# A change to a kernel

A Trainium2 kernel in raw Bass. Each change is traced through the code before it is run; then its result is given, and at the end why.

## The inputs

From the reference program:

~~~python
D_MODEL = 1024
BATCH = 1
SEQ = 512
DEPTH = 2
GRID_W = 64
CTX_LEN = 256
CONV_W = 512
CONV_K = 31
CONV_GROUPS = 8
RWKV_W = D_MODEL - CONV_W
HEAD = 64
N_HEADS = RWKV_W // HEAD
DECAY_RANK = 64
ICLR_RANK = 64
GATE_RANK = 160
SHIFT_K = 3
CONV_IN = 2 * CONV_W
RWKV_IN = 3 * RWKV_W + DECAY_RANK + ICLR_RANK + GATE_RANK
IN_COLS = CONV_IN + RWKV_IN
D_FF = -(-8 * D_MODEL // (3 * 256)) * 256
RMS_EPS = 1e-6
LN_EPS = 1e-5
GN_EPS = 64e-5
DECAY_SCALE = 0.606531
DEPTH_2 = 1
HEAD_DIM = 64
GQA_HEADS = 8
GQA_KV_HEADS = 2
GQA_GROUP = GQA_HEADS // GQA_KV_HEADS
DIFF_HEADS = 4
DIFF_V_DIM = 2 * HEAD_DIM
MIX_WIDTH = GQA_HEADS * HEAD_DIM + DIFF_HEADS * DIFF_V_DIM
A_Q_COLS = GQA_HEADS * HEAD_DIM
A_KV_COLS = GQA_KV_HEADS * HEAD_DIM
B_QK_COLS = DIFF_HEADS * 2 * HEAD_DIM
B_V_COLS = DIFF_HEADS * DIFF_V_DIM
QKV_COLS = A_Q_COLS + 2 * A_KV_COLS + 2 * B_QK_COLS + B_V_COLS
Q_BLOCK = 128
ROPE_THETA = 10000.0
N_EXPERTS = 32
TOP_K = 4
D_FF_2 = D_MODEL
SWIGLU_LIMIT = 7.0
def setup_inputs(seed=0):
    out = dict(first_inputs(seed))
    for name, value in second_inputs(seed + 1).items():
        if name != "x":
            out[name + "_2"] = value
    return out
def setup_inputs(seed=0):
    import zlib
    import numpy as np
    out = dict(_drawn_inputs(seed))
    spreads = {}
    factors = {'norm1_g': 3.325,
     'norm2_g': 4.054,
     'conv_b': 4.714,
     'cnorm_g': 6.199,
     'cnorm_b': 6.209,
     'decay_up': 3.767,
     'gn_g': 7.01,
     'gn_b': 6.611,
     'g_attn_2': 4.298,
     'gqa_q_norm_2': 8.0,
     'gqa_k_norm_2': 8.0,
     'diff_lambda_2': 2.799,
     'diff_subln_2': 3.944,
     'b_router_2': 17.981,
     'b_in_2': 8.0,
     'b_out_2': 25.687,
     'g_ffn_2': 2.785}
    for name, (base, spread) in spreads.items():
        noise = np.random.default_rng([zlib.crc32(name.encode()), seed]).standard_normal(out[name].shape)
        drawn = base * np.exp(spread * noise) if base else spread * noise
        out[name] = __import__('jax').numpy.asarray(drawn.astype(out[name].dtype))
    for name, factor in factors.items():
        out[name] = (out[name] * factor).astype(out[name].dtype)
    return out
~~~

## The kernel

This version passes the check below. Parts that the changes do not touch are left out, as marked.

~~~python
import numpy as np
from contextlib import ExitStack, contextmanager
import concourse.bass as bass
from concourse import mybir
F32 = mybir.dt.float32
U32, I32, F32R = mybir.dt.uint32, mybir.dt.int32, mybir.dt.float32r
ALU = mybir.AluOpType
ACT = mybir.ActivationFunctionType
AX_X = mybir.AxisListType.X
P = 128
DM = 1024
KT = DM // P
SEQ, CTX = 512, 256
GRID_W, GRID_R = 64, 8
GAP = 15
XO = CTX + GAP
W = XO + SEQ
# ... lines 18 to 27 left out
TK, TQ = KEYS // P, SEQ // P
NE, TOPK, CAP = 32, 4, P
# ... lines 30 to 86 left out
class Counts:
# ... lines 88 to 91 left out
    def next(self, sem, more=1):
        self.seen[sem] = self.seen.get(sem, 0) + more
        return self.value(sem, self.seen[sem])
    def skip(self, sem, more=1):
        self.seen[sem] = self.seen.get(sem, 0) + more
# ... lines 97 to 112 left out
        for sem in set(self.seen) | set(per):
# ... lines 114 to 116 left out
class Results:
# ... lines 118 to 124 left out
    def place(self, owner):
        j = self.pair(owner)
        stands = self.last.get(j, (None, 0))
        self.last[j] = (owner, self.n[owner])
        return (j,) + stands
# ... lines 130 to 144 left out
def build(nc, ins, out):
    ctx = ExitStack()
    with ctx:
        def sb(name, cols, parts=P):
            return ctx.enter_context(nc.sbuf_tensor(name, [parts, cols], F32))[:, :]
# ... lines 150 to 153 left out
        def sem(name):
            return ctx.enter_context(nc.semaphore(name))
        xt = sb("xt", KT * W).rearrange("p (k w) -> p k w", k=KT)
        ht, ht_low = (t.rearrange("p (k w) -> p k w", k=KT) for t in sb_split("ht", KT * W))
# ... lines 158 to 176 left out
        act_ff = work[:, 0:FT * (SEQ + CTX)].rearrange("p (k w) -> p k w", k=FT)
# ... lines 178 to 180 left out
        rec = work[:, zoff:zoff + 21 * 512 + 64]
        def wide(i, n=1):
# ... lines 183 to 188 stand in the diff
            assert at[0] <= work.shape[1], at[0]
            return work[:, at[0] - n:at[0]]
# ... lines 191 to 215 left out
        slots_ht = [[t.rearrange("p k w -> p (k w)")[:, SLOT * i:SLOT * i + SLOT] for i in range(2)] for t in (ht, ht_low)]
# ... lines 217 to 228 left out
        expv, rank_j, place = (carve(TQ * TOPK).rearrange("p (t j) -> p t j", t=TQ) for _ in range(3))
# ... lines 230 to 241 left out
        def Cn(name, rows=P):
            o, c = COFF[name]
            return con[0:rows, o:o + c]
# ... lines 245 to 247 left out
        ident = Cn("ident")
        id64 = Cn("id64")
# ... lines 250 to 254 left out
        ready = {o: sem(f"product_ready_{o}") for o in ("dve", "act")}
        freed = {o: sem(f"product_read_{o}") for o in ("dve", "act")}
        dve_chain = sem("dve_chain")
        cond_ready = sem("cond_ready")
        cond_spread = sem("cond_spread")
        modulated = sem("modulated")
# ... lines 261 to 266 stand in the diff
        raw_used = sem("raw_used")
        shifted = sem("shifted")
# ... lines 269 to 376 left out
            turn(r, NE - 1, last=True)
        def xs(t):
# ... lines 379 to 384 stand in the diff
            return t.rearrange("p (c r) -> p r c", r=GRID_R) if layer == 1 else t.rearrange("p (r c) -> p r c", c=GRID_W)
        def natural(t):
            return t.rearrange("p (r c) -> p r c", c=GRID_W)
        def halves(j):
            return psum[:, 2 * j, :], psum[:, 2 * j + 1, 0:CTX]
# ... lines 390 to 413 left out
        spare = xt.rearrange("p k w -> p (k w)")
# ... lines 415 to 437 left out
        def _(sp):
# ... lines 439 to 442 left out
            for s in range(RING):
                sp.dma_start(ring[:, s, :], stream[s]).then_inc(slot_loaded[s], 16)
                if s == 0:
                    for k in range(KT):
                        sp.dma_start(xs(xt[:, k, :]), ins["x_cm"][:, k, :]).then_inc(x_in, 16)
                        sp.dma_start(cs(xt[:, k, :]), ins["ctx_cm"][:, k, :]).then_inc(x_in, 16)
# ... lines 449 to 497 left out
        def _(pool):
# ... lines 499 to 501 left out
            for layer in range(2):
                pool.wait_ge(x_updated, 2 * layer + 1)
# ... lines 504 to 509 left out
            pool.dma_start(cs(xt), ins["ctx2_cm"]).then_inc(ctx2_in, 16)
# ... lines 511 to 535 left out
            def scatter(n):
# ... lines 537 to 541 left out
                pool.indirect_dma_start(sum_rows, tokens_of(n), y_sel, None, compute_op=ALU.add).then_inc(scattered, 16)
# ... lines 543 to 561 left out
        def _(pe):
# ... lines 563 to 567 left out
            def matmul(*args, **kwargs):
                mm = pe.matmul(*args, **kwargs)
                if used_up[0]:
                    mm.then_inc(slot_used, used_up[0])
                    used_up[0] = 0
                return mm
# ... lines 574 to 578 left out
            def product(owner, terms, with_ctx=True, rows=P, used=0, with_x=True):
                j, stands, n_stands = banks.place(owner)
                if stands:
                    pe.wait_ge(freed[stands], n_stands)
                px, pc = halves(j)
                n = len(terms)
                for i, (lhs, rhs) in enumerate(terms):
                    if with_x:
                        mm = matmul(px[0:rows], lhs, xs(rhs), start=(i == 0), stop=(i == n - 1))
                if with_ctx:
                    for i, (lhs, rhs) in enumerate(terms):
                        mm = matmul(pc[0:rows], lhs, cs(rhs), start=(i == 0), stop=(i == n - 1))
                mm.then_inc(ready[owner], 1)
                used_up[0] += used
            def mod_slot(wide):
                wt = take_slot().rearrange("p (k c) -> p k c", k=KT)
                j, stands, n_stands = banks.place("act")
                if stands:
                    pe.wait_ge(freed[stands], n_stands)
# ... lines 598 to 603 left out
            def mod_turn(q, rows):
                pe.wait_ge(freed["act"], row_filled[0])
                j, stands, n_stands = banks.place("act")
                if stands:
                    pe.wait_ge(freed[stands], n_stands)
                for k in range(KT):
                    mm = matmul(psum[:, 2 * j, 2 * k:2 * k + 2], rows[:, q % 2, 128 * k:128 * k + 128], Cn("quarters"), start=True, stop=True)
                mm.then_inc(ready["act"], 1)
            def by_tile(owner, terms, signal, with_ctx=True, used=0):
                j, stands, n_stands = banks.place(owner)
                if stands:
                    pe.wait_ge(freed[stands], n_stands)
                for k, (lhs, rhs) in enumerate(terms):
                    pe.wait_ge(signal, w.next(signal))
                    for f, b in parts(with_ctx):
# ... lines 619 to 626 stand in the diff
                for step, n, h in input_steps(layer):
                    if step == "mod":
# ... lines 629 to 633 left out
                    if step == "key":
                        if h:
                            pe.wait_ge(kk_sq, w.next(kk_sq))
                            product("dve", [(Cn("head_sum"), rs)])
# ... lines 638 to 643 left out
                    if n == 0:
                        by_tile(owner, [(wt[:, k, a:b], ht[:, k, :]) for k in range(KT)], h_ready)
                        continue
                    product(owner, [(wt[:, k, a:b], ht[:, k, :]) for k in range(KT)], rows=b - a,
                            used=int(h == (1 if n < 16 or n >= 20 else 2 if n < 19 else 0)))
            def group_norm(base, with_ctx):
                for t in range(4):
                    product("dve", [(Cn("head_mean"), ht[:, base + t, :])], with_ctx)
                for t in range(4):
                    pe.wait_ge(sq_grp, w.next(sq_grp))
                    product("act", [(Cn("head_mean"), scr[:, t, :])], with_ctx)
            def conv_norm(layer):
                pe.wait_ge(conv_out, layer + 1)
                for t in range(4):
                    if t >= 2:
                        pe.wait_ge(conv_centred, 4 * layer + t - 1)
                    for f, b in parts(layer == 0):
                        mm = matmul(halves(t % 2)[b], Cn("head_mean"), f(ht[:, t, :]), start=True, stop=True)
                    mm.then_inc(conv_mean, 1)
                for t in range(4):
# ... lines 664 to 667 left out
                    for f, b in parts(layer == 0):
# ... lines 669 to 805 left out
            def mix_out(gup, with_ctx):
# ... lines 807 to 810 left out
                for t in range(4):
                    j, stands, n_stands = banks.place("dve")
                    if stands:
                        pe.wait_ge(freed[stands], n_stands)
# ... lines 815 to 834 left out
            def split_product(owner, h, w_low, with_ctx, first):
                j, stands, n_stands = banks.place(owner)
                if stands:
                    pe.wait_ge(freed[stands], n_stands)
                pe.wait_ge(weights_split, w.next(weights_split))
                for k in range(KT):
                    if first:
                        pe.wait_ge(input_split, w.next(input_split))
                    for f, b in parts(with_ctx):
                        dst = halves(j)[b]
# ... lines 845 to 849 left out
            def feed_forward(with_ctx):
                w.skip(h_ready, KT)
# ... lines 852 to 858 left out
                for t in range(4):
                    parts = [take_slot().rearrange("p (k c) -> p k c", k=KT) for _ in range(3)]
                    for h in range(2):
                        j, stands, n_stands = banks.place("dve")
                        if stands:
                            pe.wait_ge(freed[stands], n_stands)
                        px, pc = halves(j)
                        dsts = ((px, CTX, 768), (pc, 0, CTX))[:2 if with_ctx else 1]
                        for dst, a, b in dsts:
                            for k in range(FT):
                                mm = matmul(dst, parts[k // 8][:, k % 8, 128 * h:128 * h + 128], act_ff[:, k, a:b],
# ... lines 870 to 876 left out
            for q in range(2):
                for _ in range(4):
# ... lines 879 to 885 stand in the diff
                pe.wait_ge(state, w.next(state))
                recurrence(lora, layer)
# ... lines 888 to 897 stand in the diff
                if slot < 8:
                    for _ in range(2):
                        mod_slot(cond_wide_2[:, 0])
            def qkv():
                pe.wait_ge(cond_spread, w.next(cond_spread))
                for n, cols in enumerate((256, 256, 128)):
                    wt = take_slot().rearrange("p (k c) -> p k c", k=KT)
                    for t in range(TK):
                        j, stands, n_stands = banks.place("act")
                        if stands:
                            pe.wait_ge(freed[stands], n_stands)
                        c = P * t if t < 2 else XO + P * (t - 2)
                        for k in range(KT):
                            if n == 0 and t == 0:
                                pe.wait_ge(h_ready, w.next(h_ready))
                            mm = matmul(psum[:, 2 * j, 0:cols], ht[:, k, c:c + P], wt[:, k, 0:cols], start=(k == 0), stop=(k == KT - 1))
# ... lines 914 to 916 left out
                for t in range(7):
                    wt = take_slot().rearrange("p (k c) -> p k c", k=KT)
                    for h in range(2):
                        product("act", [(wt[:, k, 128 * h:128 * h + 128], ht[:, k, :]) for k in range(KT)],
                                with_ctx=t in (0, 5, 6), used=h)
                    mods_after(3 + t)
                for t in range(6):
                    pe.wait_ge(head_sq, w.next(head_sq))
                    j, stands, n_stands = banks.place("act")
                    if stands:
                        pe.wait_ge(freed[stands], n_stands)
                    mm = matmul(psum[:, 2 * j, :], Cn("head_mean"), sq_buf[:, t, CTX:KEYS], start=True, stop=True)
                    if t < 2:
                        mm = matmul(psum[:, 2 * j + 1, 0:CTX], Cn("head_mean"), sq_buf[:, t, 0:CTX], start=True, stop=True)
                    mm.then_inc(ready["act"], 1)
                for t in range(14):
                    if t < 6:
                        pe.wait_ge(qk_normed, w.next(qk_normed))
                    j, stands, n_stands = banks.place("dve")
                    if stands:
                        pe.wait_ge(freed[stands], n_stands)
                    src = k_buf[:, t, CTX:KEYS] if t < 2 else q_buf[:, t - 2, :] if t < 10 else k_buf[:, t - 8, CTX:KEYS]
                    matmul(psum[:, 2 * j, :], C2("rot"), src, start=True, stop=True).then_inc(ready["dve"], 1)
            def attention():
                pe.wait_ge(roped, w.next(roped, 14))
                turned = {}
                for step, n in attention_steps():
                    head, qt, maps = GROUPS[n]
                    if step == "scores":
                        for kind, tile, key, r in maps:
                            j, stands, n_stands = banks.place("act")
                            if stands:
                                pe.wait_ge(freed[stands], n_stands)
# ... lines 950 to 953 left out
                    elif step == "turn_over":
                        pe.wait_ge(prob_ready, w.next(prob_ready))
                        j, stands, n_stands = banks.place("act")
                        if stands:
                            pe.wait_ge(freed[stands], n_stands)
# ... lines 959 to 963 left out
                    else:
                        pe.wait_ge(freed["act"], turned[n])
                        j, stands, n_stands = banks.place("act")
                        if stands:
                            pe.wait_ge(freed[stands], n_stands)
# ... lines 969 to 974 left out
                for t in range(4):
                    pe.wait_ge(head_sq, w.next(head_sq))
                    j, stands, n_stands = banks.place("act")
                    if stands:
                        pe.wait_ge(freed[stands], n_stands)
                    matmul(psum[:, 2 * j, :], Cn("mean_dm"), q_buf[:, t, :], start=True, stop=True).then_inc(ready["act"], 1)
            def routing():
                misc = take_slot()
                for t in range(TQ):
                    j, stands, n_stands = banks.place("dve")
                    if stands:
                        pe.wait_ge(freed[stands], n_stands)
# ... lines 987 to 992 left out
                for t in range(TQ):
                    j, stands, n_stands = banks.place("act")
                    if stands:
                        pe.wait_ge(freed[stands], n_stands)
# ... lines 997 to 1000 left out
                for t in range(TQ + 1):
                    j, stands, n_stands = banks.place("dve")
                    if stands:
                        pe.wait_ge(freed[stands], n_stands)
# ... lines 1005 to 1008 left out
                j, stands, n_stands = banks.place("dve")
                if stands:
                    pe.wait_ge(freed[stands], n_stands)
# ... lines 1012 to 1015 left out
                for t in range(TQ):
                    j, stands, n_stands = banks.place("act")
                    if stands:
                        pe.wait_ge(freed[stands], n_stands)
# ... lines 1020 to 1077 left out
            def experts(r):
# ... lines 1079 to 1091 left out
                per = {one_hot_ready: 1, hidden_read: 1, act_high_ready: 1, gathered: 16, y_ready: 1, x_high_ready: 1, x_low_ready: 1,
                       act_ready: 1}
                expert_turns(r, turn, lambda n: w.loop(pe, [n], per))
# ... lines 1095 to 1105 stand in the diff
            experts(0)
            pe.wait_ge(rank_ready, 1)
# ... lines 1108 to 1118 left out
            for k in range(KT):
                mm = pe.matmul(psum[:, 0, :], Cn("mean_dm"), xs(ht[:, k, :]), start=(k == 0), stop=(k == KT - 1))
            mm.then_inc(fin_ms, 1)
            pe.wait_ge(fin_x, KT)
            for t in range(TQ):
                for k in range(KT):
                    mm = pe.transpose(psum[:, 2 * t + k // 4, P * (k % 4):P * (k % 4) + P], xt[:, k, XO + P * t:XO + P * t + P], ident)
                mm.then_inc(fin_tok, 1)
        @block.vector
        def _(dve):
# ... lines 1129 to 1131 left out
            def modulation(layer, q0, q1):
# ... lines 1133 to 1136 left out
                tt(flat, flat, V(f"ada_b{layer}", KT * q0, n).rearrange("p (k c) -> p k c", c=1).to_broadcast([P, n, 2]), ALU.add
# ... lines 1138 to 1140 left out
                norm_g = V(f"norm{1 + h}{layer}", 0, 8).rearrange("p (k c) -> p k c", c=1).to_broadcast([P, KT, 2])
                stt(g[:, h], m[:, 3 * h + 1], 1.0, norm_g, ALU.add, ALU.mult).then_inc(modulated, 1)
                dve.wait_ge(modulated, w.next(modulated))
            def spread_conditions(blocks, wide):
                dve.memset(wide, 0.0).then_inc(dve_chain, 1)
                dve.wait_ge(dve_chain, w.next(dve_chain))
                for i, b in enumerate(blocks):
# ... lines 1148 to 1164 stand in the diff
                dve.memset(tmp, 0.0).then_inc(zeroed, 1)
                dve.wait_ge(zeroed, w.next(zeroed))
            def gated_value(layer, c):
                j = banks.pair("dve")
                dve.wait_ge(ready["dve"], banks.n["dve"])
                px, pc = halves(j)
                dve.wait_ge(freed["act"], gate_read[c])
                z = zp[:, c, GAP:GAP + W]
                tt(grid(xs(z), layer), natural(px), grid(xs(kk[:, c, :]), layer), ALU.mult)
                tt(cs(z), pc, cs(kk[:, c, :]), ALU.mult).then_inc(freed["dve"], 1)
                if c % 2:
                    dve.wait_ge(freed["dve"], banks.n["dve"])
            def conv_taps(layer, first, last):
                for i in range(first, last):
# ... lines 1179 to 1181 left out
                    if k:
                        dve.wait_ge(conv_tap, w.seen[conv_tap] - i + before + 1)
                        ins = stt(ht[:, c, a:W] if k == TAPS - 1 else acc, src, wt, acc, ALU.mult, ALU.add)
                    else:
                        ins = ts(acc, src, wt, V(f"conv_b{layer}", c), ALU.mult, ALU.add)
                    ins.then_inc(conv_tap, 1)
                    w.skip(conv_tap)
            def token_shift(layer, n):
# ... lines 1190 to 1198 left out
                stt(dst, src[:, 0:W], tap(0), dst, ALU.mult, ALU.add).then_inc(dve_chain, 1)
                dve.wait_ge(dve_chain, w.next(dve_chain))
                stt(dst, src[:, 2:2 + W], tap(2), dst, ALU.mult, ALU.add).then_inc(raw_used, 1)
# ... lines 1202 to 1277 left out
            def recurrence(layer):
# ... lines 1279 to 1296 left out
                def halves_of_tangents(j):
                    dve.wait_ge(read_of["rate"], c0 + 2 * j + 2)
                    ts(R_th, R_th, 0.5, 0.5, ALU.mult, ALU.add).then_inc(r_half, 1)
# ... lines 1300 to 1304 left out
                def sums_of_decays(i):
                    for g in range(2):
                        dve.tensor_tensor_scan(R_li[:, g].rearrange("p k c -> p (k c)"), Cn("scan")[:, 0:256], decay(i, g).rearrange("p k c -> p (k c)"),
                                               0.0, ALU.mult, ALU.add).then_inc(dve_chain, 1)
# ... lines 1309 to 1314 left out
                    tt(R_li[:, 1], R_lx[:, 1], decay(i, 1), ALU.add).then_inc(r_cum, 1)
                def keys(i):
                    for g in range(2):
                        tt(R_bh[:, g], at(kk, i, g), rate(i, g), ALU.mult)
                    for g in range(2):
                        stt(R_kh[:, g], rate(i, g), -1.0, k_a, ALU.add, ALU.mult).then_inc(dve_chain, 1)
                    chained(2)
                    for g in range(2):
                        stt(R_kh[:, g], R_kh[:, g], 1.0, at(rkv[:, 4:8, :], i, g), ALU.add, ALU.mult).then_inc(dve_chain, 1)
# ... lines 1324 to 1379 left out
                def new_state(i):
# ... lines 1381 to 1384 left out
                    tt(R_s, R_s, ps, ALU.add).then_inc(read_of["s"], 1)
# ... lines 1386 to 1429 left out
            def mix_out(layer):
# ... lines 1431 to 1434 left out
                for t in range(4):
                    j = banks.pair("dve")
                    dve.wait_ge(ready["dve"], banks.n["dve"])
                    for f, b in parts(layer == 0):
                        ins = tt(f(scr[:, t, :]), halves(j)[b], f(v[:, t, :]), ALU.mult)
# ... lines 1440 to 1442 left out
                    for f, b in parts(layer == 0):
                        ins = tt(f(scr[:, t, :]), f(scr[:, t, :]), f(ht[:, 4 + t, :]), ALU.add)
                    ins.then_inc(dve_chain, 1)
                dve.wait_ge(dve_chain, w.next(dve_chain, 4))
                for t in range(4):
                    j = banks.pair("dve")
                    dve.wait_ge(ready["dve"], banks.n["dve"])
# ... lines 1450 to 1456 stand in the diff
                    px, pc = halves(j)
                    x = xs(xt[:, k, :])
                    if permuted and layer == 1:
                        x = x.rearrange("p (r c) -> p c r", c=GRID_W)
                        px = px.rearrange("p (c r) -> p c r", r=GRID_R)
                    ins = stt(x, px, mod[layer % 2][:, gate, k, 0:1], x, ALU.mult, ALU.add)
                    if with_ctx:
                        c = cs(xt[:, k, :])
                        ins = stt(c, pc, mod[layer % 2][:, gate, k, 1:2], c, ALU.mult, ALU.add)
# ... lines 1466 to 1471 stand in the diff
                slot0 = FF_SLOT[layer]
                n0 = dict(banks.n)
                products = [("act", "act", "dve", "dve")[i % 4] for i in range(2 * FT)]
                def split_weights(i):
# ... lines 1476 to 1484 left out
                    w.skip(weights_split)
                split_weights(0)
                split_weights(1)
                for k in range(KT):
                    dve.wait_ge(h_ready, w.next(h_ready))
                    for f, b in parts(with_ctx):
                        ins = dve.tensor_copy(f(ht_high[:, k, :]), f(ht[:, k, :]))
                    ins.then_inc(dve_chain, 1)
                    dve.wait_ge(dve_chain, w.next(dve_chain))
                    for f, b in parts(with_ctx):
                        ins = tt(f(ht_low[:, k, :]), f(ht[:, k, :]), f(ht_high[:, k, :]).bitcast(F32), ALU.subtract)
                    ins.then_inc(input_split, 1)
                for i, owner in enumerate(products):
                    j = banks.pair(owner)
                    if owner == "dve":
                        n = i // 4 * 2 + i % 2
                        dve.wait_ge(ready["dve"], banks.n["dve"])
                        px, pc = halves(j)
                        dve.wait_ge(freed["act"], banks.n["act"] - 1 + i % 2)
                        s = silu_ff[:, n % 4, :]
                        ins = tt(act_ff[:, n, CTX:768], px, s[:, CTX:768], ALU.mult)
                        if with_ctx:
                            ins = tt(act_ff[:, n, 0:CTX], pc, s[:, 0:CTX], ALU.mult)
# ... lines 1508 to 1510 left out
            def updated():
                dve.memset(mark, 0.0).then_inc(x_updated, 1)
                dve.wait_ge(x_updated, w.next(x_updated))
            dve.wait_ge(consts_in, 32)
            dve.memset(xt[:, :, CTX:XO], 0.0).then_inc(dve_chain, 1)
# ... lines 1516 to 1523 left out
            for layer in range(2):
# ... lines 1525 to 1527 left out
                else:
                    for _ in range(2 * 5):
# ... lines 1530 to 1535 stand in the diff
                input_projection(layer)
                modulation(layer, 2, 6)
                modulation(layer + 1, 0, 2)
                dve.wait_ge(spilled, 16 * (layer + 1))
                dve.memset(R_s, 0.0).then_inc(state, 1)
                dve.wait_ge(state, w.next(state))
                recurrence(layer)
# ... lines 1543 to 1553 stand in the diff
                v = C2("lam").rearrange("p (a b c) -> p a b c", a=2, b=2)
                prod = rope_tmp[:, 0:2 * 64].rearrange("p (a c) -> p a c", a=2)
                tt(prod, v[:, :, 0, :], v[:, :, 1, :], ALU.mult).then_inc(dve_chain, 1)
                dve.wait_ge(dve_chain, w.next(dve_chain))
                dve.tensor_reduce(lam[:, 0:2], prod, AX_X, ALU.add).then_inc(lam_ready, 1)
                dve.wait_ge(lam_ready, w.next(lam_ready))
                dve.wait_ge(lam_exp, w.next(lam_exp))
                stt(lam[:, 4:5], lam[:, 3:4], -LAMBDA_INIT, lam[:, 2:3], ALU.add, ALU.subtract).then_inc(dve_chain, 1)
# ... lines 1562 to 1564 left out
            def norm_and_rope():
# ... lines 1566 to 1569 left out
                for t in range(6):
                    dve.wait_ge(gstd, w.next(gstd))
                    dst, a = (k_buf[:, t, :], 0) if t < 2 else (q_buf[:, t - 2, :], CTX)
                    stt(dst, dst, V("k_norm" if t < 2 else "q_norm"), sq_buf[:, t, a:KEYS], ALU.mult, ALU.mult).then_inc(qk_normed, 1)
                dve.wait_ge(qk_normed, w.next(qk_normed, 6))
                for t in range(14):
                    j = banks.pair("dve")
                    dve.wait_ge(ready["dve"], banks.n["dve"])
                    dst = k_buf[:, t, CTX:KEYS] if t < 2 else q_buf[:, t - 2, :] if t < 10 else k_buf[:, t - 8, CTX:KEYS]
# ... lines 1579 to 1581 left out
                    tt(dst, dst, rope_tmp, ALU.add).then_inc(roped, 1)
                    dve.wait_ge(roped, w.next(roped))
            def attention():
                numbers, n_map = [], 0
                def finish(n):
# ... lines 1587 to 1599 left out
                    stt(a, prob[:, (first + 1) % 6, :], row_inv[:, first + 1:first + 2], a, ALU.mult, ALU.add).then_inc(prob_ready, 1)
# ... lines 1601 to 1631 left out
            def routing():
                for t in range(TQ):
                    j = banks.pair("dve")
                    dve.wait_ge(ready["dve"], banks.n["dve"])
                    tt(logit[:, t, :], psum[:, 2 * j, 0:NE], C2("b_router"), ALU.add).then_inc(freed["dve"], 1)
# ... lines 1637 to 1656 left out
                dve.tensor_reduce(picked, hot.rearrange("p t j e -> p t e j"), AX_X, ALU.add).then_inc(gates_ready, 1)
                dve.wait_ge(gates_ready, w.next(gates_ready))
                dve.wait_ge(top_exp, w.next(top_exp))
                dve.tensor_reduce(esum, expv, AX_X, ALU.add).then_inc(dve_chain, 1)
# ... lines 1661 to 1671 left out
                dve.tensor_reduce(gates, hot_gate.rearrange("p t j e -> p t e j"), AX_X, ALU.add).then_inc(gates_ready, 1)
# ... lines 1673 to 1679 left out
                dve.tensor_reduce(rank_j, hot_rank, AX_X, ALU.add).then_inc(dve_chain, 1)
                dve.wait_ge(dve_chain, w.next(dve_chain))
                stt(place.bitcast(U32), rank_j, float(NE), picks, ALU.mult, ALU.add).then_inc(places_ready, 1)
# ... lines 1683 to 1718 left out
            def experts(r):
                def turn(r, e, last=False):
# ... lines 1721 to 1732 left out
                    stt(lin, lin, 1.0, glu, ALU.add, ALU.mult).then_inc(dve_chain, 1)
# ... lines 1734 to 1750 left out
            dve.wait_ge(con2_in, 16)
            dve.wait_ge(ctx2_in, 16)
            updated()
            lambdas()
            spread_conditions((1,), cond_wide_2)
            norm(0, 2, True)
# ... lines 1757 to 1763 stand in the diff
            experts(0)
            over = dve.alloc_register("over_dve")
# ... lines 1766 to 1769 left out
            for k in range(KT):
                dve.wait_ge(fin_sum, k + 1)
                x = xs(xt[:, k, :])
                ins = stt(x, psum[:, k, :], mod[0][:, 5, k, 0:1], x, ALU.mult, ALU.add)
            ins.then_inc(fin_chain, 1)
            dve.wait_ge(fin_chain, 1)
            tt(xs(ht), xs(xt), xs(xt), ALU.mult).then_inc(fin_sq, 1)
            dve.wait_ge(fin_std, 1)
            for k in range(KT):
                stt(xs(xt[:, k, :]), xs(xt[:, k, :]), V("final2", k), xs(rs), ALU.mult, ALU.mult).then_inc(fin_x, 1)
# ... lines 1780 to 1783 left out
        def _(act):
# ... lines 1785 to 1790 left out
                fn(rows[:, q % 2, 256 * i:256 * i + 256], psum[:, 2 * j, 0:256], ACT.Copy).then_inc(freed["act"], 1)
            def mod_turn(block_n, q):
# ... lines 1793 to 1805 stand in the diff
                act.wait_ge(ready["act"], banks.n["act"])
                for f, b in parts(with_ctx):
                    ins = fn(f(rs), halves(j)[b], ACT.Ln, bias=EPS)
                ins.then_inc(freed["act"], 1)
                act.wait_ge(freed["act"], banks.n["act"])
                for f, b in parts(with_ctx):
                    ins = fn(f(rs), f(rs), ACT.Exp, scale=-0.5)
                ins.then_inc(std_ready, 1)
                for k in range(0 if final else KT):
                    act.wait_ge(normed, w.next(normed))
                    for f, b in parts(with_ctx):
                        ins = fn(f(ht[:, k, :]), f(ht[:, k, :]), ACT.Identity, bias=mod[layer % 2][:, shift, k, b:b + 1])
                    ins.then_inc(h_ready, 1)
            def gate_sigmoid(layer, c):
                j = banks.pair("act")
                act.wait_ge(ready["act"], banks.n["act"])
                px, pc = halves(j)
                g = kk[:, c, :]
                fn(grid(xs(g), layer), natural(px), ACT.Sigmoid)
                fn(cs(g), pc, ACT.Sigmoid).then_inc(freed["act"], 1)
            def raw_column(layer, n):
                j = banks.pair("act")
                act.wait_ge(ready["act"], banks.n["act"])
                px, pc = halves(j)
# ... lines 1830 to 1834 left out
                fn(grid(xs(dst), layer), natural(px[0:rows]), ACT.Copy)
                fn(cs(dst), pc[0:rows], ACT.Copy).then_inc(freed["act"], 1)
# ... lines 1837 to 1841 left out
            def key_norm():
                banks.pair("dve")
                act.wait_ge(freed["dve"], banks.n["dve"])
                for f, b in parts(True):
# ... lines 1846 to 1851 left out
            def input_projection(layer):
                for step, n, h in input_steps(layer):
                    if step == "key":
                        if h:
                            key_norm()
                        else:
                            act.wait_ge(kk_raw, w.next(kk_raw))
                            fn(rs, kk[:, n, :], ACT.Square).then_inc(kk_sq, 1)
# ... lines 1860 to 1969 left out
            def feed_forward(with_ctx):
                for t in range(FT // 2):
                    for h in range(2):
# ... lines 1973 to 1975 left out
                        px, pc = halves(j)
# ... lines 1977 to 1979 left out
                        ins = fn(s[:, CTX:768], px, ACT.Silu)
                        if with_ctx:
                            ins = fn(s[:, 0:CTX], pc, ACT.Silu)
# ... lines 1983 to 1987 left out
                fn(condv[b], V(f"cond{b}", 0, 16).rearrange("p (k c) -> p k c", k=KT), ACT.Silu).then_inc(cond_ready, 1)
            for q in range(2):
# ... lines 1990 to 1999 stand in the diff
                group_norm(4, layer == 0, GN_EPS)
                for t in range(4):
                    act.wait_ge(grp_normed, w.next(grp_normed))
                    for f, b in parts(layer == 0):
                        ins = fn(f(ht[:, 4 + t, :]), f(ht[:, 4 + t, :]), ACT.Identity, bias=V(f"gn_b{layer}", t), scale=V(f"gn_g{layer}", t))
# ... lines 2005 to 2016 stand in the diff
                if slot < 8:
                    for i in range(2 * slot, 2 * slot + 2):
                        mod_part(row_2, 2 + i // 4, i % 4)
            def projections():
# ... lines 2021 to 2027 left out
                for t in range(14):
                    j = banks.pair("act")
                    act.wait_ge(ready["act"], banks.n["act"])
                    px, pc = halves(j)
                    keys = t < 2 or t >= 10
                    dst = k_buf[:, t if t < 2 else t - 8, CTX:KEYS] if keys else q_buf[:, t - 2, :]
                    fn(dst, px, ACT.Copy)
                    if keys:
                        ins = fn(k_buf[:, t if t < 2 else t - 8, 0:CTX], pc, ACT.Copy)
                    if t < 6:
                        fn(sq_buf[:, t, CTX:KEYS], px, ACT.Square)
                        if t < 2:
                            fn(sq_buf[:, t, 0:CTX], pc, ACT.Square)
# ... lines 2041 to 2047 left out
                for t in range(6):
                    j = banks.pair("act")
                    act.wait_ge(ready["act"], banks.n["act"])
                    px, pc = halves(j)
                    ins = fn(sq_buf[:, t, CTX:KEYS], px, ACT.Ln, bias=EPS)
                    if t < 2:
                        ins = fn(sq_buf[:, t, 0:CTX], pc, ACT.Ln, bias=EPS)
# ... lines 2055 to 2061 left out
            def attention():
                n_map = [0]
                for step, n in attention_steps():
# ... lines 2065 to 2080 left out
                    else:
                        j = banks.pair("act")
                        act.wait_ge(ready["act"], banks.n["act"])
                        if head < 8:
                            r = slice(64 * (head % 2), 64 * (head % 2) + 64)
                            fn(xs(ht[r, head // 2, :]), psum[r, 2 * j, :], ACT.Copy).then_inc(freed["act"], 1)
                        else:
                            fn(xs(ht[:, 4 + head - 8, :]), psum[:, 2 * j, :], ACT.Copy)
                            fn(q_buf[:, head - 8, :], psum[:, 2 * j, :], ACT.Square).then_inc(head_sq, 1)
# ... lines 2090 to 2158 left out
                act_high_part()
                gated_rows()
# ... lines 2161 to 2172 stand in the diff
            over = act.alloc_register("over_act")
            act.reg_load(over, flag[0:1, 0:1].bitcast(mybir.dt.int32))
# ... lines 2175 to 2178 left out
            fn(xs(rs), psum[:, 0, :], ACT.Ln, bias=EPS).then_inc(fin_log, 1)
            act.wait_ge(fin_log, 1)
            fn(xs(rs), xs(rs), ACT.Exp, scale=-0.5).then_inc(fin_std, 1)
def constants():
# ... lines 2183 to 2189 left out
    put("mean_dm", 1.0 / DM)
# ... lines 2191 to 2328 left out
    ins = {n: nc.dram_tensor(n, a.shape, F32, kind="ExternalInput").ap() for n, a in arrays.items()}
# ... lines 2330 to 2333 left out
~~~

## The check

Each version is built for the chip and then run in the instruction-level simulator with its race detector on. The run must end, and the outputs must be finite and agree with the reference within bounds. A version can fail by a data race, a semaphore race, a deadlock, NaN or inf, wrong values, a read of memory that it has not written, or a refusal by the build. The simulator fills memory that was never written with NaN and refuses most reads of bytes that still belong to an earlier tile.

## Change 1, to the kernel above

~~~diff
--- before.py
+++ after.py
@@ -183,6 +183,8 @@
             return rec[:, 512 * i:512 * (i + n)]
         sq_mix = work[:, 0:KT * W].rearrange("p (k w) -> p k w", k=KT)
         sq_attn = work[:, KT * W:2 * KT * W].rearrange("p (k w) -> p k w", k=KT)
+        sums_of = {"ht": [ht[:, i, :] for i in range(3)], "mix": [sq_mix[:, i, :] for i in range(3)],
+                   "attn": [sq_attn[:, i, :] for i in range(3)]}
         at = [0]
         def carve(n):
             at[0] += n
@@ -261,6 +263,7 @@
         x_updated = sem("x_updated")
         sq_act = sem("squares_act")
         x_tile = sem("x_tile")
+        sq_added = sem("squares_added")
         std_ready = sem("std_ready")
         normed = sem("normed")
         h_ready = sem("h_ready")
@@ -379,6 +382,8 @@
             return t[..., XO:XO + SEQ]
         def cs(t):
             return t[..., 0:CTX]
+        def whole(with_ctx):
+            return (lambda t: t) if with_ctx else xs
         def parts(with_ctx):
             return ((xs, 0), (cs, 1)) if with_ctx else ((xs, 0),)
         def grid(t, layer):
@@ -619,8 +624,18 @@
                         mm = matmul(halves(j)[b], lhs, f(rhs), start=(k == 0), stop=(k == KT - 1))
                 mm.then_inc(ready[owner], 1)
                 used_up[0] += used
-            def mean_square(with_ctx, squares):
-                by_tile("act", [(Cn("mean_dm"), squares[:, k, :]) for k in range(KT)], sq_act, with_ctx)
+            def mean_square(with_ctx, place):
+                pe.wait_ge(sq_added, w.next(sq_added, KT - 1))
+                j, stands, n_stands = banks.place("act")
+                if stands:
+                    pe.wait_ge(freed[stands], n_stands)
+                px, pc = halves(j)
+                total = sums_of[place][0]
+                if with_ctx:
+                    matmul(pc, Cn("mean_dm"), cs(total), start=True, stop=True)
+                for c in (0, CTX):
+                    mm = matmul(px[:, c:c + CTX], Cn("mean_dm"), xs(total)[:, c:c + CTX], start=True, stop=True)
+                mm.then_inc(ready["act"], 1)
             def input_projection(layer):
                 if layer == 1:
                     pe.wait_ge(cond_spread, w.next(cond_spread))
@@ -879,7 +894,7 @@
                     mod_slot(cond_wide[:, 0])
                 mod_turn(q, row)
             for layer in range(2):
-                mean_square(True, ht)
+                mean_square(True, "ht")
                 input_projection(layer)
                 lora, gup = take_slot(), take_slot()
                 pe.wait_ge(lo_tanh, w.next(lo_tanh))
@@ -888,10 +903,10 @@
                 group_norm(4, layer == 0)
                 mix_out(gup, layer == 0)
                 output_projection(layer == 0)
-                mean_square(layer == 0, sq_mix)
+                mean_square(layer == 0, "mix")
                 feed_forward(layer == 0)
             else:
-                mean_square(False, ht)
+                mean_square(False, "ht")
             def mods_after(slot):
                 if slot % 2 == 0 and 2 <= slot:
                     mod_turn(slot // 2 + 1, row_2)
@@ -1095,11 +1110,11 @@
                 act_split()
                 expert_out(r, NE, 0)
                 flush(pe.transpose(psum[:, 0, 0:P], ident, ident))
-            mean_square(True, ht)
+            mean_square(True, "ht")
             qkv()
             attention()
             output_projection_2()
-            mean_square(False, sq_attn)
+            mean_square(False, "attn")
             routing()
             assert slot[0] == MIX_SLOTS - 1
             pe.wait_ge(bias_split, 1)
@@ -1148,17 +1163,26 @@
                     ins = dve.tensor_copy(wide[:, i, :, 0:2], condv[b])
                 ins.then_inc(cond_spread, 1)
                 dve.wait_ge(cond_spread, w.next(cond_spread))
+            def add_square(k, place, with_ctx):
+                total, *squares = sums_of[place]
+                f = whole(with_ctx)
+                dve.wait_ge(sq_act, w.next(sq_act, 2 if k == 1 else 1))
+                tt(f(total), f(total), f(squares[k % 2]), ALU.add).then_inc(sq_added, 1)
+                dve.wait_ge(sq_added, w.next(sq_added))
             def norm(which, layer, with_ctx, final=None):
                 banks.pair("act")
                 dve.wait_ge(std_ready, w.next(std_ready))
                 for k in range(KT):
                     if final:
                         stt(xs(xt[:, k, :]), xs(xt[:, k, :]), V(final, k), xs(rs), ALU.mult, ALU.mult).then_inc(x_tile, 1)
+                        if k >= 2:
+                            add_square(k - 1, "ht", True)
                         continue
                     for f, b in parts(with_ctx):
                         ins = stt(f(ht[:, k, :]), f(xt[:, k, :]), gain[layer % 2][:, which, k, b:b + 1], f(rs), ALU.mult, ALU.mult)
                     ins.then_inc(normed, 1)
                 if final:
+                    add_square(KT - 1, "ht", True)
                     dve.wait_ge(x_tile, w.next(x_tile, KT))
             def clear_pads():
                 dve.memset(zp, 0.0)
@@ -1450,7 +1474,7 @@
                     for f, b in parts(layer == 0):
                         ins = tt(f(ht[:, 4 + t, :]), halves(j)[b], f(scr[:, t, :]), ALU.mult)
                     ins.then_inc(freed["dve"], 1)
-            def add_gated(gate, layer, with_ctx, permuted):
+            def add_gated(gate, layer, with_ctx, permuted, place):
                 for k in range(KT):
                     j = banks.pair("dve")
                     dve.wait_ge(ready["dve"], banks.n["dve"])
@@ -1466,6 +1490,9 @@
                     ins.then_inc(freed["dve"], 1)
                     dve.wait_ge(freed["dve"], banks.n["dve"])
                     dve.sem_inc(x_tile, 1)
+                    if k >= 2:
+                        add_square(k - 1, place, with_ctx)
+                add_square(KT - 1, place, with_ctx)
                 w.skip(x_tile, KT)
             def feed_forward(layer):
                 with_ctx = layer == 0
@@ -1530,6 +1557,8 @@
                         banks.pair("act")
                 clear_pads()
                 if layer == 0:
+                    for k in range(1, KT):
+                        add_square(k, "ht", True)
                     modulation(0, 0, 2)
                 norm(0, layer, True)
                 w.skip(h_ready, KT)
@@ -1543,11 +1572,11 @@
                 group_norm(4, layer == 0)
                 mix_out(layer)
                 dve.wait_ge(restored, 16 * (layer + 1))
-                add_gated(2, layer, layer == 0, True)
+                add_gated(2, layer, layer == 0, True, "mix")
                 updated()
                 norm(1, layer, layer == 0)
                 feed_forward(layer)
-                add_gated(5, layer, layer == 0, False)
+                add_gated(5, layer, layer == 0, False, "ht")
             updated()
             norm(0, 1, False, "final1")
             def lambdas():
@@ -1757,7 +1786,7 @@
             norm_and_rope()
             attention()
             modulation(2, 2, 6)
-            add_gated(2, 2, False, False)
+            add_gated(2, 2, False, False, "attn")
             updated()
             norm(1, 2, False)
             routing()
@@ -1793,13 +1822,19 @@
                 j = banks.pair("act")
                 act.wait_ge(ready["act"], banks.n["act"])
                 fn(mod[block_n % 2][:, q].rearrange("p k c -> p (k c)"), psum[:, 2 * j, 0:16], ACT.Copy).then_inc(freed["act"], 1)
-            def norm(shift, layer, with_ctx, squares, final=False, by_tile=True, modulations=0):
+            def squares(place, with_ctx, by_tile=True):
+                total, *temps = sums_of[place]
+                f = whole(with_ctx)
                 for k in range(KT):
                     if by_tile:
                         act.wait_ge(x_tile, w.next(x_tile))
-                    for f, b in parts(with_ctx):
-                        ins = fn(f(squares[:, k, :]), f(xt[:, k, :]), ACT.Square)
-                    ins.then_inc(sq_act, 1)
+                    if k >= 3:
+                        act.wait_ge(sq_added, w.next(sq_added))
+                    fn(f(temps[k % 2] if k else total), f(xt[:, k, :]), ACT.Square).then_inc(sq_act, 1)
+                w.skip(sq_added, 2)
+            def norm(shift, layer, with_ctx, place=None, final=False, modulations=0):
+                if place:
+                    squares(place, with_ctx)
                 if modulations:
                     act.wait_ge(modulated, w.next(modulated, modulations))
                 j = banks.pair("act")
@@ -1990,10 +2025,11 @@
                 for i in range(4):
                     mod_part(row, q, i)
                 mod_turn(0, q)
+                if q == 0:
+                    act.wait_ge(x_updated, 1)
+                    squares("ht", True, by_tile=False)
             for layer in range(2):
-                if layer == 0:
-                    act.wait_ge(x_updated, 1)
-                norm(0, layer, True, ht, by_tile=layer > 0, modulations=1 + layer)
+                norm(0, layer, True, "ht" if layer else None, modulations=1 + layer)
                 act.wait_ge(zeroed, w.next(zeroed))
                 input_projection(layer)
                 recurrence(layer)
@@ -2005,12 +2041,12 @@
                     ins.then_inc(y_scaled, 1)
                 for _ in range(8 + 8):
                     banks.pair("dve")
-                norm(3, layer, layer == 0, sq_mix)
+                norm(3, layer, layer == 0, "mix")
                 feed_forward(layer == 0)
                 for _ in range(8):
                     banks.pair("dve")
             else:
-                norm(0, 1, False, ht, final=True)
+                norm(0, 1, False, "ht", final=True)
             def mods_after(slot):
                 if slot % 2 == 0 and 2 <= slot:
                     mod_turn(2, slot // 2 + 1)
@@ -2161,12 +2197,12 @@
             act.wait_ge(ctx2_in, 16)
             act.wait_ge(lam_ready, w.next(lam_ready))
             fn(lam[:, 2:4], lam[:, 0:2], ACT.Exp).then_inc(lam_exp, 1)
-            norm(0, 2, True, ht, modulations=2)
+            norm(0, 2, True, "ht", modulations=2)
             projections()
             attention()
             for _ in range(8):
                 banks.pair("dve")
-            norm(3, 2, False, sq_attn)
+            norm(3, 2, False, "attn")
             routing()
             experts(0)
             act.wait_ge(rank_ready, 1)
~~~

### Trace

1. The hunks, in the diff's order.
- `sums_of` names three tiles (a total and two temps) in each of `ht`, `sq_mix` and `sq_attn`.
- A new semaphore, `sq_added`.
- `whole(with_ctx)` gives the full row, gap included, or `xs`.
- PE `mean_square` waits for 7 adds, then makes one matmul for the context and two of 256 columns for x, all from the total.
- PE callers pass place names: "ht", "mix", "attn".
- DVE gains `add_square`, called in `norm` with `final`, in `add_gated`, and once before `modulation(0, 0, 2)`.
- ACT gains `squares`, which `norm` calls when `place` is given. The first layer's call moves between q = 0 and q = 1.

2. Do the temps pair up? ACT writes k = 0 to the total and k to `temps[k % 2]`: k = 1 to temps[1], k = 2 to temps[0], k = 3 to temps[1], k = 7 to temps[1]. `add_square(k)` reads `squares[k % 2]`, the same list. At k = 3 ACT waits for the first add (k = 1), which frees temps[1]; at k = 7 it waits for the fifth (k = 5). The indices agree.

3. Do the counts agree? ACT increments `sq_act` 8 times per call. DVE waits for 2 at k = 1 and 1 for each of k = 2 to 7, which makes 8. DVE increments `sq_added` 7 times; ACT waits 5 times and skips 2; PE takes `KT - 1` = 7. All three agree per call.

4. Can one call's `ht[:, 0, :]` be overwritten while PE reads it? ACT leaves a `norm` only after `ready["act"]`, which follows PE's matmuls, and DVE writes `ht` only after `std_ready`. PE has waited for all seven adds, so the temps are free for the next call too. Closed by those waits.

5. Are the new matmuls legal? With context, `pc` takes 256 columns and `px` two pieces of 256 columns, in banks 2j+1 and 2j. The two x pieces share a bank, both with `start=True`. The Trainium skill's PSUM page says `first_mm` clears written-bits over the bank without clearing data; nothing accumulates after either piece, so both keep their values. Closed.

6. Does `whole` read unwritten bytes? The printed `dve.memset(xt[:, :, CTX:XO], 0.0)` fills the gap of `xt`. Tiles 0, 1 and 2 get full rows from ACT before DVE adds them. What the spill and restore leave in the gap is in lines left out; the matmuls take only `cs(total)` and `xs(total)`, so the gap does not enter the means.

7. The first call: ACT, after `mod_turn(0, q)` with q = 0, waits `x_updated` for 1 and squares without `x_tile`. DVE runs `add_square(k, "ht", True)` for k = 1 to 7 before `modulation(0, 0, 2)`. DVE therefore depends on ACT having passed q = 0, and ACT's later adds depend on DVE having reached the loop. The lines that feed `x_updated` the first time are left out; nothing printed makes that first increment depend on ACT's q = 1. No cycle shows.

8. The calls inside `add_gated`. For "mix" in layer 0, DVE increments `x_tile` at k = 0, 1, 2 and then waits in `add_square(1, ...)` for two squares. ACT at that point has passed its `y_scaled` loop and stands in `norm(3, layer, ...)`, whose `squares` waits only for `x_tile` at k = 0, 1, 2. It delivers k = 0 and 1. At k = 7 DVE adds 6, then 7. The "ht" call after the feed-forward runs likewise, ACT having left `feed_forward`. In "attn", `modulation(2, 2, 6)` precedes `add_gated`, and ACT's `norm(3, 2, False, "attn")` follows its attention. These close.

9. The remaining caller is DVE `norm(0, 1, False, "final1")`. The calls before it number five: the first, mix layer 0, ht for layer 1, mix layer 1, and ht for the final norm. ACT's `sq_act` then stands at 5 × 8 = 40. DVE passes `std_ready`, writes tiles 0, 1, 2 with `x_tile` increments, and at k = 2 calls `add_square(1, "ht", True)`. That waits for `w.next(sq_act, 2)`, that is 42. Which ACT instruction makes 41 and 42?

10. The sixth set of squares comes from `norm(0, 2, True, "ht", modulations=2)`. On ACT's stream, the lines before it are:
`act.wait_ge(ctx2_in, 16)`
`act.wait_ge(lam_ready, w.next(lam_ready))`
`fn(lam[:, 2:4], lam[:, 0:2], ACT.Exp).then_inc(lam_exp, 1)`
So ACT must see `lam_ready` first. The printed increment of `lam_ready` is `dve.tensor_reduce(lam[:, 0:2], prod, AX_X, ALU.add).then_inc(lam_ready, 1)`, inside DVE `lambdas()`.

11. Could `lambdas()` run before the final norm? Its `def` stands after the call `norm(0, 1, False, "final1")`, and its printed call comes after `dve.wait_ge(con2_in, 16)`, `dve.wait_ge(ctx2_in, 16)` and `updated()`. All are on DVE, after the final norm. DVE's wait for 42 stands ahead of them in the same stream, and waits hold the stream. So DVE waits for ACT's square, while ACT waits for DVE's reduction.

12. Could an earlier value satisfy either wait? DVE's own `dve.wait_ge(lam_ready, w.next(lam_ready))` follows the single reduction, which fits a count from 0 to 1. On `sq_act`, ACT's only printed increment is in `squares`, and the fifth call has ended at 40. Before the change DVE never waited for squares: PE did, through `by_tile` on `sq_act`, so DVE could finish the final norm and reach `lambdas()`. The hunk in `norm` takes that freedom away. The cycle holds on every schedule.

13. Weighing. Indices, counts, matmul shapes and buffer reuse close on printed lines, and the first five calls run through. The sixth forms a certain cycle: DVE at tile 2 of the final norm, ACT at `lam_ready`. No earlier race or unwritten read was found in printed lines. The forecast is a hang at the boundary between the first and second halves.

Verdict before the run: it deadlocks (chance of passing: 3 in 100).

### Result

The version deadlocked.

~~~text
DeadlockException: Deadlock detected!
simulate(): machine quiescent with 16 timeline(s) still parked — deadlock:
  core 0 I-19392: parked on SemWait { wait: SyncWait { sync_type: semaphore, id: 119, ant_name: Some("squares_added"), wait_mode: sem_ge_imm, wait_value: Some(42), wait_reg: None }, receive_overhead_ns: 12 }
  core 0 I-28157: parked on SemWait { wait: SyncWait { sync_type: semaphore, id: 117, ant_name: Some("squares_act"), wait_mode: sem_ge_imm, wait_value: Some(42), wait_reg: None }, receive_overhead_ns: 7 }
  core 0 I-31563: parked on SemWait { wait: SyncWait { sync_type: semaphore, id: 184, ant_name: Some("ctx2_in"), wait_mode: sem_ge_imm, wait_value: Some(16), wait_reg: None }, receive_overhead_ns: 4 }
  core 0 I-33092: parked on SemWait { wait: SyncWait { sync_type: semaphore, id: 107, ant_name: Some("slot_used"), wait_mode: sem_ge_reg, wait_value: None, wait_reg: Some("SP_tmp_81") }, receive_overhead_ns: 0 }
[cut]
~~~

## Trying a fix

Steps 9 to 11 found it. DVE is parked on squares_act for 42 and PE on squares_added for 42. ACT stands at ctx2_in for 16, one line before step 10's lam_ready. The adds must follow DVE's ctx2_in wait and lambdas().

~~~diff
--- before.py
+++ after.py
@@ -1176,6 +1176,4 @@
                     if final:
                         stt(xs(xt[:, k, :]), xs(xt[:, k, :]), V(final, k), xs(rs), ALU.mult, ALU.mult).then_inc(x_tile, 1)
-                        if k >= 2:
-                            add_square(k - 1, "ht", True)
                         continue
                     for f, b in parts(with_ctx):
@@ -1183,5 +1181,4 @@
                     ins.then_inc(normed, 1)
                 if final:
-                    add_square(KT - 1, "ht", True)
                     dve.wait_ge(x_tile, w.next(x_tile, KT))
             def clear_pads():
@@ -1783,4 +1780,6 @@
             lambdas()
             spread_conditions((1,), cond_wide_2)
+            for k in range(1, KT):
+                add_square(k, "ht", True)
             norm(0, 2, True)
             norm_and_rope()
~~~

DVE now finishes the final norm and its eight x_tile increments, passes ctx2_in and lambdas(), and only then waits for squares. ACT can pass ctx2_in and lam_ready and start them. The sixth call still makes seven adds, so sq_act ends at 48 and sq_added at 42. The remaining risk is a fault in the second half that the hang hid, such as a full-row read of the gap after restore or the attn adds. Chance of passing: 85 in 100.

The patched version passed the check.

The pass confirms that the order was the fault and that Pool's left-out wait before the `ctx2_in` DMA needs none of the moved adds; the patched version was not run on a chip. The patch cures it, giving up only the adds' interleaving with the final norm. "must follow" `lambdas()` is too strong: `lam_ready` is raised inside it, at the `tensor_reduce`. Before `spread_conditions` looks possible too, though untested.

## Why change 1 failed

The rule comes from the code: a wait may not stand ahead, on its stream, of an increment that its producer needs, directly or through another engine, before it can produce what the wait counts. Before the change PE alone waited for these squares, so DVE could finish the final norm and go on to raise `lam_ready`. The run stopped one link earlier, with ACT at `ctx2_in`, which Pool's DMA raises. That the DMA completed once the adds had moved shows that it too depended on DVE getting past them.

A chip would hang as well: the Trainium skill's page on debugging hangs lists unsatisfiable semaphore waits as a cause.

The trace in hindsight. Steps 9 to 11 decided it with 40, 42 and the order of `lambdas()`.

Step 13, "ACT at `lam_ready`", names the wrong stop: ACT was held at the wait before it, which step 10 quoted and did not follow. Step 11's "ACT waits for DVE's reduction" is false for the same reason, though `lam_ready` would have held ACT next. Step 7's "ACT's later adds" are squares; DVE makes the adds.

Steps 6 and 7 rested partly on left-out lines. The failing run settled that the first five calls ran through, step 7's included, and the patched version's pass bears out step 6 for the sixth call, which reads full rows after the restore. Neither run shows what Pool waits for before the `ctx2_in` DMA.

To carry over. When a change adds a wait to an engine, as when an accumulation moves there from another, list for each call the new wait and every wait that the producer must pass first. Check that none of those needs, directly or through a third engine, an increment standing later on the waiting engine's own stream.
